# A change to a kernel

A Trainium2 kernel in Tile. Each change is traced through the code before it is run; then its result is given, and at the end why.

## The inputs

From the reference program:

~~~python
D_MODEL = 1024
BATCH = 1
SEQ = 512
DEPTH = 2
N_MIXERS = 2
CONV_CHANNELS = D_MODEL
CONV_WIDTH = 31
HEAD_DIM = 64
HEADS_PER_GROUP = 4
DILATION_PAIRS = ((128, 1), (512, 4), (2048, 16))
N_GROUPS = len(DILATION_PAIRS)
N_HEADS = N_GROUPS * HEADS_PER_GROUP
D_ATTN = N_HEADS * HEAD_DIM
N_BUCKETS = 32
REL_MAX_DISTANCE = 2048
D_FF = -(-8 * D_MODEL // (3 * 256)) * 256
EPS = 1e-6
N_CONV_LAYERS = (DEPTH + 1) // 2
N_ATTN_LAYERS = DEPTH // 2
NEG_INF = -1e30
DEPTH_2 = 1
RET_HEADS = 8
DSA_HEADS = 8
RET_WIDTH = RET_HEADS * HEAD_DIM
DSA_WIDTH = DSA_HEADS * HEAD_DIM
MIX_WIDTH = RET_WIDTH + DSA_WIDTH
IDX_HEADS = 8
IDX_DIM = 64
TOPK_MAX = 256
RET_CHUNK = 128
Q_BLOCK = 128
D_FF_2 = 2816
CONV_WIDTH_2 = 3
ROPE_THETA = 10000.0
IN_SIZES = (RET_WIDTH, RET_WIDTH, RET_WIDTH, RET_WIDTH,
            DSA_WIDTH, HEAD_DIM, HEAD_DIM,
            IDX_HEADS * IDX_DIM, IDX_DIM, IDX_HEADS)
_drawn_inputs = setup_inputs
def setup_inputs(seed=0):
    out = dict(first_inputs(seed))
    for name, value in second_inputs(seed + 1).items():
        if name != "x":
            out[name + "_2"] = value
    return out
def setup_inputs(seed=0):
    import zlib
    import numpy as np
    out = dict(_drawn_inputs(seed))
    spreads = {}
    factors = {'conv_b_pw1': 2.685,
     'conv_ln_b': 3.103,
     'mix_norm_post_2': 3.507,
     'ffn_norm_pre_2': 3.483,
     'ffn_norm_post_2': 5.084,
     'conv_b_2': 7.058}
    for name, (base, spread) in spreads.items():
        noise = np.random.default_rng([zlib.crc32(name.encode()), seed]).standard_normal(out[name].shape)
        drawn = base * np.exp(spread * noise) if base else spread * noise
        out[name] = __import__('jax').numpy.asarray(drawn.astype(out[name].dtype))
    for name, factor in factors.items():
        out[name] = (out[name] * factor).astype(out[name].dtype)
    return out
~~~

## The kernel

This version passes the check below. Parts that the changes do not touch are left out, as marked.

~~~python
import math
import numpy as np
import concourse.bass as bass
import concourse.tile as tile
from concourse import mybir
F32 = mybir.dt.float32
F32R = mybir.dt.float32r
AF = mybir.ActivationFunctionType
ALU = mybir.AluOpType
AX = mybir.AxisListType
PSUM = bass.MemoryType.PSUM
P = 128
T = 512
D = 1024
KD = D // P
FF = 2816
MF = FF // P
HALF = MF // 2
EPS = 1e-6
NEG = -1e30
CW = 31
HD = 64
DIL = ((128, 1), (512, 4), (2048, 16))
NRET = 8
ACC = ALU.add
MUL = ALU.mult
SUB = ALU.subtract
UW = CW - 1 + T + 1
PE_GROUPS = [0, 0, 0, 4, 8, 8, 8, 8]
VEC = {}
def _layout():
    o = 0
    for n, w in (("nm0", 8), ("nf0", 8), ("nm1", 8), ("nf1", 8), ("fin", 8), ("bpw1", 16), ("wdw", 8 * CW), ("wdq", 8 * 32), ("bdw", 8),
                 ("lng", 8), ("lnb", 8), ("bpw2", 8), ("pre2", 8), ("post2", 8), ("fpre2", 8), ("fpost2", 8),
                 ("cw", 3 * 2 * MF), ("cb", 2 * MF)):
        VEC[n] = (o, w)
        o += w
    return o
NV = _layout()
def t5_bucket(dist):
    n = np.maximum(dist, 0)
    nf = np.maximum(n, 1).astype(np.float32)
    large = 16 + (np.log(nf / np.float32(16)) / np.float32(math.log(2048 / 16)) * np.float32(16)).astype(np.int32)
    return np.where(n < 16, n, np.minimum(large, 31))
def const_arrays():
    c = {}
    c["ident"] = np.eye(P, dtype=np.float32)
    c["quad"] = np.ascontiguousarray(np.tile(np.eye(32, dtype=np.float32), (4, 1)))
    c["anti"] = np.ascontiguousarray(np.eye(P, dtype=np.float32)[::-1])
    oh = np.zeros((32, 3, 384), np.float32)
    inv = np.full((4, 3, 384), 8 * NEG, np.float32)
    e = np.arange(383)
    dist = 255 - e
    for g, (w, d) in enumerate(DIL):
        step = 4 if g == 2 else 1
        ok = (dist >= 0) & (dist <= (128 if g == 0 else 127)) & (dist % step == 0)
        b = t5_bucket(dist * d // step)
        for i in np.nonzero(ok)[0]:
            oh[b[i], g, i] = 1.0
            inv[:, g, i] = 0.0
    c["onehot"] = oh
    c["inval"] = inv
    return c
def block2_consts():
    c = {}
    inv = 10000.0 ** (-np.arange(0, HD, 2, dtype=np.float32) / HD)
    ang = np.arange(T, dtype=np.float32)[:, None] * inv[None, :].astype(np.float32)
    cos, sin = np.cos(ang).T.astype(np.float32), np.sin(ang).T.astype(np.float32)
    c["ropeC"] = np.ascontiguousarray(np.tile(cos, (4, 1)))
    c["ropeS"] = np.ascontiguousarray(np.concatenate([-sin, sin, -sin, sin], 0))
    lg = np.log(1.0 - 2.0 ** (-5.0 - np.arange(NRET, dtype=np.float64)))
    pos = np.arange(P)
    diff = pos[None, :] - pos[:, None]
    dec = np.where(diff >= 0, np.exp(lg[:, None, None] * np.maximum(diff, 0)), 0.0) * HD ** -0.5
    order = [0, 2, 4, 6, 1, 3, 5, 7]
    c["decT"] = np.ascontiguousarray(dec[order].transpose(1, 0, 2)).astype(np.float32)
    head = np.arange(P) // HD
    c["bdiag"] = (head[:, None] == head[None, :]).astype(np.float32)
    xi = np.exp(lg[:, None] * (pos + 1.0)[None, :])
    c["xi"] = np.stack([xi[2 * k + head] for k in range(4)], 1).astype(np.float32)
    c["zeta"] = np.ascontiguousarray((np.exp(lg[:, None] * (P - 1.0 - pos)[None, :]) * HD ** -0.5).T).astype(np.float32)
    gc = np.exp(lg * P)
    c["gamC"] = np.stack([gc[2 * k + head] for k in range(4)], 1).astype(np.float32)
    i = np.arange(P)
    c["causal"] = np.where(i[None, :] <= i[:, None], 0.0, 8 * NEG).astype(np.float32)
    return c
def _units_m(w, pad=None):
    k, n = w.shape
    return np.ascontiguousarray(w.reshape(k // P, P, n // P, P).transpose(2, 1, 0, 3)).reshape(n // P, P, k)
def _units_pair(a, b):
    ua, ub = _units_m(a), _units_m(b)
    return np.ascontiguousarray(np.stack([ua, ub], 1)).reshape(-1, P, a.shape[0])
def _units_down(w):
    k, n = w.shape
    blk = w.reshape(2, HALF, P, 2, 512).transpose(0, 3, 1, 2, 4).reshape(2, 2 * HALF // 2, 2, P, 512)
    return np.ascontiguousarray(blk.transpose(0, 1, 3, 2, 4)).reshape(2, HALF, P, 1024)
def _cols(v):
    return np.ascontiguousarray(v.reshape(-1, P).T)
def prep(inp):
    f = lambda n: np.asarray(inp[n])
    a = {}
    a["xT"] = np.ascontiguousarray(f("x")[0].T).reshape(KD, P, T)
    w = f("conv_w_pw1")[0]
    a["w_pw1"] = _units_pair(w[:, :D], w[:, D:])
    a["w_pw2"] = _units_m(f("conv_w_pw2")[0])
    for l in range(2):
        a[f"w_gu{l}"] = _units_pair(f("ffn_w_gate")[l], f("ffn_w_up")[l])
        a[f"w_dn{l}"] = _units_down(f("ffn_w_down")[l])
    w = f("attn_w_qkv")[0]
    qc, kc, vc = w[:, :768], w[:, 768:1536], w[:, 1536:]
    qk = np.concatenate([x[:, g * 256:(g + 1) * 256] for g in range(3) for x in (qc, kc)], 1)
    a["w_qk"] = _units_m(qk)
    v = vc.reshape(2, 4, P, 3, 256).transpose(3, 0, 2, 1, 4)
    a["w_v"] = np.ascontiguousarray(v).reshape(6, P, 1024)
# ... lines 115 to 119 left out
    a["w_f2"] = _units_m(np.concatenate([ik, ak, iq] + qk + [rg, aq], 1))
    a["w_ia"] = np.ascontiguousarray(np.concatenate([iw, av], 1).reshape(KD, P, 72).transpose(1, 0, 2)).reshape(1, P, 576)
    a["w_rv"] = np.ascontiguousarray(rv.reshape(4, 2, P, 512).transpose(0, 2, 1, 3)).reshape(4, P, 1024)
    a["w_out2"] = _units_m(f("w_out_2")[0])
# ... lines 124 to 127 left out
    def put(n, x):
        o, wd = VEC[n]
        vec[:, o:o + wd] = x
# ... lines 131 to 135 left out
    put("bpw1", _cols(f("conv_b_pw1")[0]))
    put("wdw", f("conv_w_dw")[0].reshape(CW, KD, P).transpose(2, 1, 0).reshape(P, -1))
    w = np.concatenate([f("conv_w_dw")[0], np.zeros((1, D), np.float32)], 0)
    put("wdq", w.reshape(8, 4, KD, 4, 32).transpose(1, 4, 2, 3, 0).reshape(P, -1))
    put("bdw", _cols(f("conv_b_dw")[0]))
    put("lng", _cols(f("conv_ln_g")[0]))
    put("lnb", _cols(f("conv_ln_b")[0]))
# ... lines 143 to 153 left out
class Kern:
    def __init__(self, tc, A, O, stop=None):
        self.tc, self.nc, self.A, self.O, self.stop = tc, tc.nc, A, O, stop
        self.NR, self.NH = 3, 5
    def weight_order(self):
        A = self.A
        u = []
        def all_of(n, lo=0, hi=None):
            for i in range(lo, A[n].shape[0] if hi is None else hi):
                u.append(A[n][i])
        all_of("w_pw1")
        all_of("w_pw2")
        def ffn(l):
            for h in range(2):
                all_of(f"w_gu{l}", h * 2 * HALF, (h + 1) * 2 * HALF)
                for i in range(HALF):
                    u.append(A[f"w_dn{l}"][h, i])
        ffn(0)
        all_of("w_qk", 0, 8)
# ... lines 173 to 185 left out
    def start_stream(self):
        self.units = self.weight_order()
        self.upos = 0
        self.ready = []
    def _prep_unit(self):
        if self.upos >= len(self.units):
            return
        src = self.units[self.upos]
# ... lines 194 to 196 left out
        raw = self.wp.tile([P, 1024], F32, tag="raw", name="raw", bufs=self.NR)
        nc.sync.dma_start(raw[:, :n], src)
        h = self.wp.tile([P, 1024], F32R, tag="wh", name="wh", bufs=self.NH)
        nc.scalar.activation(h[:, :n], raw[:, :n], AF.Copy)
        lo = self.wp.tile([P, 1024], F32R, tag="wl", name="wl", bufs=self.NH)
        nc.vector.tensor_tensor(lo[:, :n], raw[:, :n], h.bitcast(F32)[:, :n], op=SUB)
        self.ready.append((h, lo))
    def unit(self):
        self._prep_unit()
        return self.ready.pop(0)
    def v(self, name, i):
        o = VEC[name][0] + i
        return self.vec[:, o:o + 1]
    def tmp(self, name="t", dt=F32, bufs=None, cols=T):
        return self.tp.tile([P, cols], dt, tag=name, name=name, **({} if bufs is None else {"bufs": bufs}))
    def psb(self, shape=None, name="mm"):
        return self.pp.tile(shape or [P, T], F32, tag="mm", name=name, bufs=6)
    def aux(self, shape=None, name="aux"):
        return self.pp.tile(shape or [P, T], F32, tag="aux", name=name, bufs=2)
    def mm3(self, ps, lh, ll, rh, rl, start, stop):
        nc = self.nc
        nc.tensor.matmul(ps, lh, rh, start=start, stop=False)
        nc.tensor.matmul(ps, lh, rl, start=False, stop=False)
        nc.tensor.matmul(ps, ll, rh, start=False, stop=stop)
    def split(self, src, h, l):
        self.nc.scalar.activation(h, src, AF.Copy)
        self.nc.vector.tensor_tensor(l, src, h.bitcast(F32), op=SUB)
    def prod_m(self, nm, rh, rl, evac, first=4, K=KD):
        i = 0
        while i < nm:
            g = first if i == 0 else 1
            ws = [self.unit() for _ in range(g)]
            ps = [self.psb() for _ in range(g)]
            for k in range(K):
                for j in range(g):
                    s = slice(k * P, (k + 1) * P)
                    self.mm3(ps[j], ws[j][0][:, s], ws[j][1][:, s], rh[k], rl[k], k == 0, k == K - 1)
            for j in range(g):
                evac(i + j, ps[j])
            i += g
    def sq_start(self):
        self.sqacc = [None, None]
    def sq_add(self, src, which=0):
        nc = self.nc
        acc = self.sqacc[which]
        s = self.tmp("sq", bufs=2) if acc is not None else self.tmp("sqacc", bufs=2)
        nc.scalar.activation(s, src, AF.Square)
        if acc is None:
            self.sqacc[which] = s
        else:
            nc.gpsimd.tensor_tensor(acc, acc, s, op=ACC)
    def colsum(self, acc, ps):
        for b in range(4):
            self.nc.tensor.matmul(ps[:, b:b + 1], acc[:, b * P:(b + 1) * P], self.ones[:, 0:1], start=True, stop=True)
    def rstd_of(self, ps, n=4, dim=D):
        nc = self.nc
        m = self.sp.tile([P, n], F32, tag="ms", name="ms", bufs=2)
        nc.vector.tensor_scalar(m, ps, 1.0 / dim, EPS, op0=MUL, op1=ACC)
        r = self.sp.tile([P, n], F32, tag="rs", name="rs", bufs=4)
        nc.gpsimd.tensor_tensor(r, m, self.mhalf[:, 0:1].to_broadcast([P, n]), op=ALU.pow)
        return r
    def tok_bcast(self, r, out=None):
        nc = self.nc
        ps = self.aux()
        for b in range(4):
            nc.tensor.matmul(ps[:, b * P:(b + 1) * P], r[:, b:b + 1].to_broadcast([P, P]), self.ident, start=True,
                             stop=True)
        if out is None:
            out = self.tmp("rstdB", bufs=2)
        nc.scalar.activation(out, ps, AF.Copy)
        return out
    def rms_finish(self):
        ps = self.aux()
        self.colsum(self.sqacc[0], ps)
        r = self.rstd_of(ps[:, 0:4])
        return r, self.tok_bcast(r)
    def feed(self, c, gname):
        nc = self.nc
        g = self.v(gname, c)
        h = self.ap.tile([P, T], F32R, tag="xh", name="xh")
        l = self.ap.tile([P, T], F32R, tag="xl", name="xl")
        nc.scalar.activation(h, self.x[c], AF.Copy, scale=g)
        nc.vector.scalar_tensor_tensor(l, self.x[c], g, h.bitcast(F32), op0=MUL, op1=SUB)
        self.xh[c], self.xl[c] = h, l
        self.sq_add(self.x[c])
    def ffn_tail(self, gate, up, mids):
        nc = self.nc
        mid = self.tmp("t")
        nc.vector.tensor_tensor(mid, gate, up, op=MUL)
        h = self.mp.tile([P, T], F32R, tag="mh", name="mh")
        l = self.mp.tile([P, T], F32R, tag="ml", name="ml")
        self.split(mid, h, l)
        mids.append((h, l))
    def ffn(self, chunk_fn, last_fn, first):
        nc = self.nc
        for half in range(2):
            mids = self.mids = []
            self.half = half
            self.prod_m(2 * HALF, self.xh, self.xl, chunk_fn, first=first if half == 0 else 1)
            cur = None
            nb = 0
            for grp in range(2):
                ps = [self.psb() for _ in range(4)]
                for k in range(HALF):
                    if nb % 2 == 0:
                        cur = self.unit()
                    o = (nb % 2) * 512
                    nb += 1
                    for j in range(4):
                        s = slice(o + j * P, o + (j + 1) * P)
                        self.mm3(ps[j], cur[0][:, s], cur[1][:, s], mids[k][0], mids[k][1], k == 0, k == HALF - 1)
                for j in range(4):
                    last_fn(grp * 4 + j, ps[j], half)
    def ffn1_chunk(self, i, ps):
        nc = self.nc
        t = self.tmp("t")
        nc.vector.tensor_tensor(t, ps, self.rB, op=MUL)
        if i % 2 == 0:
            s = self.tmp("sg", bufs=2)
            nc.scalar.activation(s, t, AF.Silu)
            self.gate = s
        else:
            self.ffn_tail(self.gate, t, self.mids)
    def ffn_last(self, after):
        def f(c, ps, half):
            self.nc.vector.tensor_tensor(self.x[c], ps, self.x[c], op=ACC)
            if half == 1:
                after(c)
        return f
    def conv_layer(self):
        nc = self.nc
        tc = self.tc
        with tc.tile_pool(name="conv", bufs=1) as cp:
            a_t, us, self.U, self.W = {}, {}, {}, {}
            def pw1(i, ps):
                c = i // 2
                t = self.tmp("t")
                if i == 0:
                    self.r0, self.rB = self.rms_finish()
                nc.vector.tensor_tensor(t, ps, self.rB, op=MUL)
                if i % 2 == 0:
                    a_t[c] = t
                    return
                s = self.tmp("sg", bufs=2)
                nc.scalar.activation(s, t, AF.Sigmoid, bias=self.v("bpw1", 8 + c))
                u = cp.tile([P, UW], F32, tag="u", name="u", bufs=6)
                nc.vector.memset(u[:, :CW - 1], 0.0)
                nc.vector.memset(u[:, UW - 1:], 0.0)
                nc.vector.scalar_tensor_tensor(u[:, CW - 1:UW - 1], a_t[c], self.v("bpw1", c), s, op0=ACC, op1=MUL)
                us[c] = u
                if PE_GROUPS[c]:
                    self.shifts(c, u, cp)
            self.prod_m(16, self.xh, self.xl, pw1, first=2)
            vs = {}
            self.lsq = []
            for c in range(KD):
                self.dw(c, us[c], cp, vs)
            self.ln(vs, cp)
            def pw2(c, ps):
                nc.vector.scalar_tensor_tensor(self.x[c], ps, self.v("bpw2", c), self.x[c], op0=ACC, op1=ACC)
                self.feed(c, "nf0")
            self.sq_start()
            yh, yl = self.yh, self.yl
            self.prod_m(8, yh, yl, pw2, first=4)
    def shifts(self, c, u, cp):
        nc = self.nc
        scr = self.dp.tile([P, UW], F32, name=f"uscr{c}")
        nc.sync.dma_start(scr, u)
        U = cp.tile([P, 4, UW - 3], F32, tag="U", name="U", bufs=3)
        for s in range(4):
            src = scr[:, s:s + UW - 3].rearrange("(r c) i -> c r i", r=4)
            nc.sync.dma_start(U[32 * s:32 * s + 32], src)
        W = cp.tile([P, 32, 32], F32, tag="W", name="W", bufs=2)
        o = VEC["wdq"][0] + 32 * c
        nc.gpsimd.tensor_tensor(W, self.quad[:, None, :].to_broadcast([P, 32, 32]),
                                self.vec[:, o:o + 32, None].to_broadcast([P, 32, 32]), op=MUL)
        self.U[c], self.W[c] = U, W
    def wtap(self, c, j):
        o = VEC["wdw"][0] + c * CW + j
        return self.vec[:, o:o + 1]
    def dw(self, c, u, cp, vs):
        nc = self.nc
        ng = PE_GROUPS[c]
        vt = cp.tile([P, T], F32, tag=f"v{c}", name=f"v{c}")
        ps = None
        if ng:
            ps = self.psb()
            U, W = self.U[c], self.W[c]
            for g in range(ng):
                for r in range(4):
                    nc.tensor.matmul(ps[32 * r:32 * r + 32, :], W[:, 8 * r + g], U[:, r, 4 * g:4 * g + T], start=g == 0,
                                     stop=g == ng - 1)
        j = 4 * ng
        if j < CW:
            nc.vector.tensor_scalar(vt, u[:, j:j + T], self.wtap(c, j), self.v("bdw", c), op0=MUL, op1=ACC)
            j += 1
            while j < CW:
                nc.vector.scalar_tensor_tensor(vt, u[:, j:j + T], self.wtap(c, j), vt, op0=MUL, op1=ACC)
                j += 1
            if ps is not None:
                nc.vector.tensor_tensor(vt, ps, vt, op=ACC)
        if c == 0:
            pm = self.aux()
            nc.tensor.matmul(pm, self.onesP, vt, start=True, stop=True)
            self.sh = cp.tile([P, T], F32, tag="shift", name="shift")
            nc.scalar.activation(self.sh, pm, AF.Copy, scale=1.0 / P)
        if ng * 4 >= CW:
            nc.vector.scalar_tensor_tensor(vt, ps, self.v("bdw", c), self.sh, op0=ACC, op1=SUB)
        else:
            nc.vector.tensor_tensor(vt, vt, self.sh, op=SUB)
        vs[c] = vt
        q = self.tmp("sq", bufs=2)
        if c == 0:
            q = cp.tile([P, T], F32, tag="qacc", name="qacc")
        nc.scalar.activation(q, vt, AF.Square)
        if c == 0:
            self.qacc = q
            self.vacc = cp.tile([P, T], F32, tag="vacc", name="vacc")
            nc.scalar.activation(self.vacc, vt, AF.Copy)
        elif c < 6:
            nc.gpsimd.tensor_tensor(self.vacc, self.vacc, vt, op=ACC)
            nc.gpsimd.tensor_tensor(self.qacc, self.qacc, q, op=ACC)
        else:
            self.lsq.append((vt, q))
    def ln(self, vs, cp):
        nc = self.nc
        ps = self.aux()
        parts = [(self.vacc, self.qacc)] + self.lsq
        for i in range(2):
            for b in range(4):
                for n, pair in enumerate(parts):
                    nc.tensor.matmul(ps[:, 4 * i + b:4 * i + b + 1], pair[i][:, b * P:(b + 1) * P], self.ones[:, 0:1],
                                     start=n == 0, stop=n == len(parts) - 1)
        st = self.sp.tile([P, 8], F32, tag="lnst", name="lnst")
        nc.vector.tensor_scalar(st, ps[:, 0:8], 1.0 / D, None, op0=MUL)
        m2 = self.sp.tile([P, 4], F32, tag="lnm2", name="lnm2")
        nc.vector.tensor_tensor(m2, st[:, 0:4], st[:, 0:4], op=MUL)
        var = self.sp.tile([P, 4], F32, tag="lnvar", name="lnvar")
        nc.vector.scalar_tensor_tensor(var, st[:, 4:8], EPS, m2, op0=ACC, op1=SUB)
        r = self.sp.tile([P, 4], F32, tag="rs", name="rs", bufs=4)
        nc.gpsimd.tensor_tensor(r, var, self.mhalf[:, 0:1].to_broadcast([P, 4]), op=ALU.pow)
        muB = self.tok_bcast(st[:, 0:4], cp.tile([P, T], F32, name="muB"))
        rB = self.tok_bcast(r, cp.tile([P, T], F32, name="rB2"))
        warm = self.sp.tile([P, 1], F32, name="warm")
        nc.scalar.activation(warm, self.ones, AF.Silu)
        self.yh, self.yl = {}, {}
        for c in range(KD):
            t = self.tmp("t")
            nc.vector.tensor_tensor(t, vs[c], muB, op=SUB)
            nc.vector.tensor_tensor(t, t, rB, op=MUL)
            s = self.tmp("sg", bufs=2)
            nc.scalar.activation(s, t, AF.Silu, scale=self.v("lng", c), bias=self.v("lnb", c))
            h = self.ap.tile([P, T], F32R, tag="xh", name="yh")
            l = self.ap.tile([P, T], F32R, tag="xl", name="yl")
            self.split(s, h, l)
            self.yh[c], self.yl[c] = h, l
    def attn_bias(self, bp):
        nc, A = self.nc, self.A
        rel = bp.tile([32, 12], F32, name="rel")
        nc.scalar.dma_start(rel, A["rel"])
        oh = bp.tile([32, 3, 384], F32, name="onehot")
        nc.scalar.dma_start(oh, A["onehot"])
        inv = bp.tile([4, 3, 384], F32, name="inval")
        nc.scalar.dma_start(inv, A["inval"])
        self.fr = self.dp.tile([12, 384], F32, name="fr")
        for g in range(3):
            ps = self.aux([P, T])
            nc.tensor.matmul(ps[0:4, 0:384], rel[:, g * 4:(g + 1) * 4], oh[:, g], start=True, stop=True)
            f = bp.tile([4, 384], F32, tag="frow", name="frow", bufs=2)
            nc.vector.scalar_tensor_tensor(f, ps[0:4, 0:384], 8.0, inv[:, g], op0=MUL, op1=ACC)
            nc.scalar.dma_start(self.fr[g * 4:(g + 1) * 4, :], f)
    def bias_tiles(self, bp):
        nc, A = self.nc, self.A
        anti = bp.tile([P, P], F32, name="anti")
        nc.gpsimd.dma_start(anti, A["anti"])
        self.bias = []
        for g in range(3):
            lo = 0 if g == 0 else 128
            n = 256 - lo
            bt = bp.tile([P, 4, n], F32, name=f"bias{g}")
            for h in range(4):
                hk = self.tmp("t")
                row = self.fr[g * 4 + h]
                src = bass.AP(row.tensor, row.offset + lo, [[1, P], [1, n]])
                nc.gpsimd.dma_start(hk[:, :n], src)
                ps = self.aux()
                nc.tensor.matmul(ps[:, :n], anti, hk[:, :n], start=True, stop=True)
                nc.vector.tensor_copy(bt[:, h], ps[:, :n])
            self.bias.append(bt)
    def tok_view(self, ap, g):
        return ap.rearrange("(b p) c -> p b c", p=P) if g == 0 else ap.rearrange("(p b) c -> p b c", b=4)
    def perm(self, ap):
        return ap.rearrange("p (i r) -> p r i", r=4)
    def qk_evac(self, g, kind, pair, ps):
        nc = self.nc
        if g == 0:
            nat = self.tmp("t")
            nc.vector.tensor_tensor(nat, ps, self.rB, op=MUL)
        else:
            nat = self.tmp("t")
            nc.vector.tensor_tensor(nat.rearrange("p (r i) -> p r i", r=4), self.perm(ps), self.perm(self.rB), op=MUL)
        bp = self.bp
        out = []
        if kind == 0:
            for hh in range(2):
                a, b = (slice(0, 64), slice(64, 128)) if hh == 0 else (slice(64, 128), slice(0, 64))
                q = bp.tile([P, T], F32R, tag="qs", name="qs", bufs=5)
                nc.scalar.activation(q[a], nat[a], AF.Copy)
                nc.vector.tensor_tensor(q[b], nat[a], q[a].bitcast(F32), op=SUB)
                out.append(q)
            self.qs[g, pair] = out
        else:
            kl = bp.tile([P, T], F32R, tag="kl", name="kl", bufs=2)
            for hh in range(2):
                a, b = (slice(0, 64), slice(64, 128)) if hh == 0 else (slice(64, 128), slice(0, 64))
                kh = bp.tile([P, T], F32R, tag="khh", name="khh", bufs=5)
                nc.scalar.activation(kh[a], nat[a], AF.Copy)
                nc.scalar.activation(kh[b], nat[a], AF.Copy)
                nc.vector.tensor_tensor(kl[a], nat[a], kh[a].bitcast(F32), op=SUB)
                out.append(kh)
            self.ks[g, pair] = (out, kl)
    def scores(self, g, h):
        nc, bp = self.nc, self.bp
        pair, hh = divmod(h, 2)
        q = self.qs[g, pair][hh]
        khs, kl = self.ks[g, pair]
        kh = khs[hh]
        a = slice(0, 64) if hh == 0 else slice(64, 128)
# ... lines 525 to 527 left out
        for t in range(nb):
            ps = self.psb()
            pt = bp.tile([P, T], F32, tag="pr", name="pr", bufs=12)
            tiles.append(pt)
            for i in range(T // per):
                n = t * 2 + i if g == 0 else i
                lo = 128 if (g == 0 and n == 0) else 0
                o = slice(i * per + lo, (i + 1) * per)
                ksl = slice((n - 1) * P + lo, (n + 1) * P) if g == 0 else slice(n * P, (n + 1) * P)
                qsl = slice(n * P, (n + 1) * P)
                nc.tensor.matmul(ps[:, o], q[:, qsl], kh[:, ksl], start=True, stop=False)
                nc.tensor.matmul(ps[:, o], q[a, qsl], kl[a, ksl], start=False, stop=True)
            for i in range(T // per):
                n = t * 2 + i if g == 0 else i
                lo = 128 if (g == 0 and n == 0) else 0
                o = slice(i * per + lo, (i + 1) * per)
                nc.vector.tensor_tensor_reduce(pt[:, o], ps[:, o], self.bias[g][:, h, lo:], 0.125, -3e38, ALU.add, ALU.max,
                                               self.st[:, g, n, 0, h:h + 1])
        nm = self.sp.tile([P, 4], F32, tag="nm", name="nm", bufs=4)
        nc.vector.tensor_scalar(nm, self.st[:, g, :, 0, h], -1.0, None, op0=MUL)
        for t in range(nb):
            for i in range(T // per):
                n = t * 2 + i if g == 0 else i
                lo = 128 if (g == 0 and n == 0) else 0
                o = slice(i * per + lo, (i + 1) * per)
                nc.scalar.activation(tiles[t][:, o], tiles[t][:, o], AF.Exp, bias=nm[:, n:n + 1],
                                     accum_out=self.st[:, g, n, 1, h:h + 1])
        self.prob[g, h] = tiles
    def v_proj(self, g):
        nc = self.nc
        w = [self.unit() for _ in range(2)]
        vt = self.bp.tile([P, 4, 256], F32, tag="vt", name="vt", bufs=2)
        def stat(t, b):
            return t[:, b * P:(b + 1) * P] if g == 0 else self.perm(t)[:, b, :]
        for b in range(4):
            if b % 2 == 0:
                ps = self.psb()
            o = ps[:, (b % 2) * 256:(b % 2) * 256 + 256]
            for k in range(KD):
                wh, wl = w[k // 4]
                s = slice((k % 4) * 256, (k % 4) * 256 + 256)
                xh, xl = stat(self.xh[k], b), stat(self.xl[k], b)
                nc.tensor.matmul(o, xh, wh[:, s], start=k == 0, stop=False)
                nc.tensor.matmul(o, xh, wl[:, s], start=False, stop=False)
                nc.tensor.matmul(o, xl, wh[:, s], start=False, stop=k == KD - 1)
            if b % 2 == 1:
                for i in range(2):
                    nc.scalar.activation(vt[:, b - 1 + i], ps[:, i * 256:(i + 1) * 256], AF.Copy,
                                         scale=self.rperm[g][:, b - 1 + i:b + i])
        self.vt[g] = vt
    def combine(self):
        nc, sp = self.nc, self.sp
        sc = self.dp.tile([T, 24], F32, name="stats")
# ... lines 581 to 583 left out
        cb = sp.tile([P, 2, 4, 24], F32, name="cb")
# ... lines 585 to 587 left out
        m = sp.tile([P, 8, 4], F32, name="cm")
        nc.vector.tensor_tensor(m, c[:, :, 0, 0], c[:, :, 1, 0], op=ALU.max)
        nc.vector.tensor_tensor(m, m, c[:, :, 2, 0], op=ALU.max)
        e = sp.tile([P, 3, 8, 4], F32, name="ce")
# ... lines 592 to 594 left out
        d = sp.tile([P, 3, 8, 4], F32, name="cd")
# ... lines 596 to 599 left out
        rc = sp.tile([P, 8, 4], F32, name="crc")
        nc.vector.reciprocal(rc, d[:, 0])
        self.cw = []
        for g in range(3):
            o = 4 * min(g, 1)
            w = sp.tile([P, 4, 4], F32, name=f"cw{g}")
            nc.vector.tensor_tensor(w, e[:, g, o:o + 4], rc[:, o:o + 4], op=MUL)
            self.cw.append(w)
    def pv(self, g, pair):
        nc, bp = self.nc, self.bp
        cur, prev = [], []
        for hh in range(2):
            tiles = self.prob[g, 2 * pair + hh]
            ps = self.psb()
            for n in range(4):
                src = tiles[n // 2][:, (n % 2) * 256 + 128:(n % 2) * 256 + 256] if g == 0 else tiles[0][:, n * P:(n + 1) * P]
                nc.tensor.transpose(ps[:, n * P:(n + 1) * P], src, self.ident)
            pc = bp.tile([P, T], F32, tag="pT", name="pT", bufs=4)
            nc.scalar.activation(pc, ps, AF.Copy)
            cur.append(pc)
            if g == 0:
                ps = self.psb()
# ... lines 622 to 624 left out
                pc = bp.tile([P, T], F32, tag="pT", name="pT", bufs=4)
                nc.vector.tensor_copy(pc[:, P:], ps[:, P:])
                prev.append(pc)
        po = self.psb()
        v = self.vt[g]
        for n in range(4):
            for hh in range(2):
                h = 2 * pair + hh
                o = po[:, n * P + hh * 64:n * P + hh * 64 + 64]
                two = g == 0 and n > 0
                nc.tensor.matmul(o, cur[hh][:, n * P:(n + 1) * P], v[:, n, h * 64:h * 64 + 64], start=True, stop=not two)
                if two:
                    nc.tensor.matmul(o, prev[hh][:, n * P:(n + 1) * P], v[:, n - 1, h * 64:h * 64 + 64], start=False,
                                     stop=True)
        ob = bp.tile([P, T], F32, tag="ob", name="ob", bufs=2)
        nc.scalar.activation(ob, po, AF.Copy)
        self.ob[g, pair] = ob
    def o_out(self, g, pair):
        nc = self.nc
        ob = self.ob[g, pair]
        w = self.cw[g][:, :, 2 * pair:2 * pair + 2, None].to_broadcast([P, 4, 2, 64])
        obv = ob.rearrange("p (n h d) -> p n h d", n=4, h=2)
        nc.vector.tensor_tensor(obv, obv, w, op=MUL)
# ... lines 648 to 650 left out
        h = self.ap.tile([P, T], F32R, tag="xh", name="oh")
        l = self.ap.tile([P, T], F32R, tag="xl", name="ol")
        if g == 0:
            self.split(pt, h, l)
        else:
            self.split(pt.rearrange("p (r i) -> p r i", r=4), self.perm(h), self.perm(l))
        self.oh[2 * g + pair], self.ol[2 * g + pair] = h, l
    def attention_layer(self):
        nc, tc = self.nc, self.tc
        self.qs, self.ks, self.prob, self.vt, self.oh, self.ol, self.ob = {}, {}, {}, {}, {}, {}, {}
        with tc.tile_pool(name="attn", bufs=1) as bp:
            self.bp = bp
            self.r0, self.rB = self.rms_finish()
            rscr = self.dp.tile([T, 1], F32, name="rscr")
            nc.sync.dma_start(rscr.rearrange("(b p) c -> p b c", p=P), self.r0[:, :, None])
            t = self.sp.tile([P, 4, 1], F32, name="rperm")
# ... lines 667 to 669 left out
            self.st = self.sp.tile([P, 3, 4, 2, 4], F32, name="st")
            def evac(i, ps):
                g, kind, pair = i // 4, (i // 2) % 2, i % 2
                self.qk_evac(g, kind, pair, ps)
            def scores(g):
                for h in range(4):
                    self.scores(g, h)
# ... lines 677 to 694 left out
            def last(c, ps):
                nc.vector.tensor_tensor(self.x[c], ps, self.x[c], op=ACC)
                self.feed(c, "nf1")
            oh, ol = dict(self.oh), dict(self.ol)
            self.prod_m(8, oh, ol, last, first=4, K=6)
    def between(self, c):
        nc = self.nc
        self.sq_add(self.x[c])
        nc.scalar.activation(self.x[c], self.x[c], AF.Copy, scale=self.v("fin", c))
        g = self.v("pre2", c)
        h = self.ap.tile([P, T], F32R, tag="xh", name="xh")
        l = self.ap.tile([P, T], F32R, tag="xl", name="xl")
        nc.scalar.activation(h, self.x[c], AF.Copy, scale=g)
        nc.vector.scalar_tensor_tensor(l, self.x[c], g, h.bitcast(F32), op0=MUL, op1=SUB)
        self.xh[c], self.xl[c] = h, l
        self.sq_add(self.x[c], 1)
    def b2_norm(self):
        nc = self.nc
        ps = self.aux()
# ... lines 714 to 716 left out
        m = self.sp.tile([P, 4], F32, name="b2m")
# ... lines 718 to 720 left out
        self.r12 = self.sp.tile([P, 4], F32, name="r12")
        nc.vector.tensor_tensor(self.r12, r1, r2, op=MUL)
        self.rB = self.tok_bcast(self.r12)
        r1B = self.tok_bcast(r1)
        for c in range(KD):
            nc.gpsimd.tensor_tensor(self.x[c], self.x[c], r1B, op=MUL)
    def slot(self, name="sl", dt=F32):
        return self.bp.tile([P, T], dt, tag="slot", name=name, bufs=26)
    def rope(self, ps, out):
        nc, bp = self.nc, self.bp
        raw = bp.tile([P, T], F32, tag="rp", name="rp", bufs=3)
        nc.scalar.activation(raw, ps, AF.Copy)
        sw = bp.tile([P, T], F32, tag="rp", name="rp", bufs=3)
        for q in range(4):
            o = 32 * (q ^ 1)
            nc.gpsimd.dma_start(sw[32 * q:32 * q + 32, :], raw[o:o + 32, :])
        nc.vector.tensor_tensor(raw, raw, self.cr, op=MUL)
        nc.gpsimd.tensor_tensor(sw, sw, self.sr, op=MUL)
        nc.vector.tensor_tensor(out, raw, sw, op=ACC)
    def stack_q(self, nat):
        nc = self.nc
        out = []
        for hh in range(2):
            a, b = (slice(0, 64), slice(64, 128)) if hh == 0 else (slice(64, 128), slice(0, 64))
            q = self.slot("qs", F32R)
            nc.scalar.activation(q[a], nat[a], AF.Copy)
            nc.vector.tensor_tensor(q[b], nat[a], q[a].bitcast(F32), op=SUB)
            out.append(q)
        return out
    def f2_evac(self, i, ps):
        nc = self.nc
        if i == 0:
# ... lines 753 to 755 left out
            for hh in range(2):
# ... lines 757 to 761 left out
                nc.vector.tensor_tensor(kl[b], nat[a], kh[a].bitcast(F32), op=SUB)
                self.kk.append((kh, kl))
        elif i < 5 or i >= 17:
            nat = self.tmp("t")
            self.rope(ps, nat)
            (self.iq if i < 5 else self.aq).extend(self.stack_q(nat))
        elif i < 13:
            c, k = divmod(i - 5, 2)
            t = self.slot("rqk")
            self.rope(ps, t)
            (self.rk if k else self.rq).append(t)
        else:
            t = self.tmp("t")
            nc.vector.tensor_tensor(t, ps, self.rB, op=MUL)
            s = self.slot("gate")
            nc.scalar.activation(s, t, AF.Silu)
            self.sg.append(s)
    def ia_proj(self):
        nc, bp = self.nc, self.bp
        wh, wl = self.unit()
        ps = self.psb()
        for b in range(4):
            o = ps[:, b * 72:(b + 1) * 72]
            for k in range(KD):
                s = slice(k * 72, (k + 1) * 72)
                xh, xl = self.xh[k][:, b * P:(b + 1) * P], self.xl[k][:, b * P:(b + 1) * P]
                nc.tensor.matmul(o, xh, wh[:, s], start=k == 0, stop=False)
                nc.tensor.matmul(o, xh, wl[:, s], start=False, stop=False)
                nc.tensor.matmul(o, xl, wh[:, s], start=False, stop=k == KD - 1)
        self.iw = bp.tile([P, 4, 8], F32, name="iw")
        self.av = bp.tile([P, 4, 64], F32, name="av")
# ... lines 793 to 796 left out
    def rv_proj(self):
        nc = self.nc
        ps = [self.psb() for _ in range(4)]
        for k in range(KD):
            if k % 2 == 0:
                wh, wl = self.unit()
            s = slice((k % 2) * 512, (k % 2) * 512 + 512)
            for b in range(4):
                xh, xl = self.xh[k][:, b * P:(b + 1) * P], self.xl[k][:, b * P:(b + 1) * P]
                nc.tensor.matmul(ps[b], xh, wh[:, s], start=k == 0, stop=False)
                nc.tensor.matmul(ps[b], xh, wl[:, s], start=False, stop=False)
                nc.tensor.matmul(ps[b], xl, wh[:, s], start=False, stop=k == KD - 1)
        self.rv = []
        for b in range(4):
            v = self.slot("rv")
            nc.scalar.activation(v, ps[b], AF.Copy, scale=self.r12[:, b:b + 1])
            self.rv.append(v)
    def index(self):
        nc, bp = self.nc, self.bp
# ... lines 816 to 818 left out
        for tb in range(1, 4):
            work.append(bp.tile([P, (tb + 1) * P], F32, name=f"isc{tb}"))
        for h in range(8):
            q = self.iq[h]
            for tb in range(1, 4):
                n = (tb + 1) * P
                w = work[tb - 1]
                ps = self.psb()
                nc.tensor.matmul(ps[:, :n], q[:, tb * P:(tb + 1) * P], kh[:, :n], start=True, stop=False)
                nc.tensor.matmul(ps[:, :n], q[:, tb * P:(tb + 1) * P], kl[:, :n], start=False, stop=True)
                r = self.tmp("t")
                nc.scalar.activation(r[:, :n], ps[:, :n], AF.Relu)
# ... lines 831 to 837 left out
        for r in range(16):
            for tb in range(1, 4):
                w = work[tb - 1]
                m8 = self.sp.tile([P, 8], F32, tag="m8", name="m8", bufs=4)
                nc.vector.max(m8, w)
                nc.vector.match_replace(w, m8, w, -3e38)
        for tb in range(1, 4):
            w = work[tb - 1]
            nc.vector.tensor_scalar(w, w, -2.9e38, 8 * NEG, op0=ALU.is_gt, op1=MUL)
            self.sel.append(w)
    def retention(self):
        nc, bp, sp = self.nc, self.bp, self.sp
        R = None
        self.ro = []
        for n in range(4):
# ... lines 853 to 859 left out
            for q in range(2):
                ps = self.psb()
                for i in range(4):
                    a = slice(q * 64, q * 64 + 64)
                    nc.tensor.matmul(ps[:, i * P:(i + 1) * P], self.rk[i][a, tok], self.rq[i][a, tok], start=True, stop=True)
                s = self.slot("sT")
                nc.vector.tensor_tensor(s, ps, self.decT[:, 4 * q:4 * q + 4].rearrange("p h c -> p (h c)"), op=MUL)
                sT.append(s)
            if n < 3:
                pk = self.psb()
# ... lines 870 to 875 left out
                for c in range(4):
                    s = slice(c * P, (c + 1) * P)
                    nc.tensor.matmul(pst[:, s], kz[:, s], self.rv[n][:, s], start=True, stop=True)
            po = self.psb()
            for c in range(4):
                s = slice(c * P, (c + 1) * P)
                if n > 0:
                    nc.tensor.matmul(po[:, s], rqx[:, s], R[:, s], start=True, stop=False, skip_group_check=True)
                for h in (2 * c, 2 * c + 1):
                    nc.tensor.matmul(po[:, h * HD:(h + 1) * HD], sT[h % 2][:, c * P:(c + 1) * P],
                                     self.rv[n][:, h * HD:(h + 1) * HD], start=n == 0, stop=True, skip_group_check=True)
            if n < 3:
                Rn = self.slot("R")
# ... lines 889 to 894 left out
                R = Rn
# ... lines 896 to 898 left out
            ss = sp.tile([P, 8], F32, tag="rss", name="rss", bufs=2)
# ... lines 900 to 902 left out
            nc.vector.tensor_tensor(o.rearrange("p (h d) -> p h d", h=8), po.rearrange("p (h d) -> p h d", h=8),
                                    rs[:, :, None].to_broadcast([P, 8, HD]), op=MUL)
            self.ro.append(o)
    def mix_out(self, o, n, base, gate):
        nc = self.nc
# ... lines 908 to 921 left out
    def dsa_s(self, tb):
# ... lines 923 to 925 left out
        m = sp.tile([P, 8], F32, tag="dm", name="dm", bufs=2)
        den = sp.tile([P, 8], F32, tag="dden", name="dden", bufs=2)
        nm = sp.tile([P, 8], F32, tag="dnm", name="dnm", bufs=2)
        pr = []
        for h in range(8):
            q = self.aq[h]
            ps = self.psb()
            nc.tensor.matmul(ps[:, :n], q[:, tb * P:(tb + 1) * P], kh[:, :n], start=True, stop=False)
            nc.tensor.matmul(ps[:, :n], q[:, tb * P:(tb + 1) * P], kl[:, :n], start=False, stop=True)
            p = self.slot("pr")
            nc.vector.tensor_tensor_reduce(p[:, :n], ps[:, :n], self.sel[tb], 0.125, -3e38, ALU.add, ALU.max, m[:, h:h + 1])
            nc.vector.tensor_scalar(nm[:, h:h + 1], m[:, h:h + 1], -1.0, None, op0=MUL)
            nc.scalar.activation(p[:, :n], p[:, :n], AF.Exp, bias=nm[:, h:h + 1], accum_out=den[:, h:h + 1])
            pr.append(p)
        rd = sp.tile([P, 8], F32, tag="drd", name="drd", bufs=2)
        nc.vector.reciprocal(rd, den)
# ... lines 942 to 962 left out
    def mix2(self):
        nc, tc, A = self.nc, self.tc, self.A
        with tc.tile_pool(name="mix2", bufs=1) as bp:
            self.bp = bp
            for nme, at, shape in (("decT", "decT", [P, 8, P]), ("xi", "xi", [P, 4, P]), ("zeta", "zeta", [P, 8]),
                                   ("gamC", "gam", [P, 4]), ("bdiag", "bdiag", [P, P]), ("causal", "causal", [P, P]), ("ropeC", "cr", [P, T]),
                                   ("ropeS", "sr", [P, T])):
                t = bp.tile(shape, F32, name=nme)
# ... lines 971 to 987 left out
            for c in range(KD):
                self.oh[c] = self.ap.tile([P, T], F32R, tag="xh", name="oh")
                self.ol[c] = self.ap.tile([P, T], F32R, tag="xl", name="ol")
            nxt = self.dsa_s(0)
            for n in range(4):
                self.mix_out(self.ro[n], n, 0, True)
            for tb in range(4):
                cur = nxt
# ... lines 996 to 998 left out
            if self.stop in ("ret", "att"):
                for c in range(KD):
                    k = c % 4 + (4 if self.stop == "att" else 0)
                    nc.vector.tensor_tensor(self.x[c], self.oh[k].bitcast(F32), self.ol[k].bitcast(F32), op=ACC)
# ... lines 1003 to 1005 left out
            def last(c, ps):
                y = self.slot("y")
                nc.scalar.activation(y, ps, AF.Copy)
                self.sq_add(ps)
                ys[c] = y
            self.prod_m(8, self.oh, self.ol, last, first=4)
            r, rB = self.rms_finish()
            self.sq_start()
            for c in range(KD):
                self.post(c, ys[c], rB, "post2")
                self.feed(c, "fpre2")
    def post(self, c, y, rB, g):
        nc = self.nc
        nc.vector.scalar_tensor_tensor(y, y, self.v(g, c), rB, op0=MUL, op1=MUL)
        nc.vector.tensor_tensor(self.x[c], self.x[c], y, op=ACC)
    def ffn2(self):
        nc, tc = self.nc, self.tc
        with tc.tile_pool(name="mid2", bufs=11) as self.mp, tc.tile_pool(name="y2", bufs=8) as yp:
# ... lines 1024 to 1026 left out
            def chunk(i, ps):
                m = self.half * HALF + i // 2 + (MF if i % 2 else 0)
                cw = self.vec[:, VEC["cw"][0] + 3 * m:VEC["cw"][0] + 3 * m + 3]
                pad = yp.tile([P, 2 + T], F32, tag="pad", name="pad", bufs=2)
                nc.vector.memset(pad[:, 0:2], 0.0)
                nc.vector.tensor_tensor(pad[:, 2:], ps, self.rB, op=MUL)
                t = self.tmp("t")
                nc.scalar.activation(t, pad[:, 0:T], AF.Identity, scale=cw[:, 0:1], bias=self.v("cb", m))
                nc.vector.scalar_tensor_tensor(t, pad[:, 1:T + 1], cw[:, 1:2], t, op0=MUL, op1=ACC)
                nc.vector.scalar_tensor_tensor(t, pad[:, 2:T + 2], cw[:, 2:3], t, op0=MUL, op1=ACC)
# ... lines 1037 to 1042 left out
            def last(c, ps, half):
                if half == 0:
                    ys[c] = yp.tile([P, T], F32, name="y")
                    nc.scalar.activation(ys[c], ps, AF.Copy)
                else:
                    nc.vector.tensor_tensor(ys[c], ps, ys[c], op=ACC)
                    self.sq_add(ys[c])
            self.ffn(chunk, last, 4)
            r, rB = self.rms_finish()
            for c in range(KD):
                self.post(c, ys[c], rB, "fpost2")
                nc.sync.dma_start(self.O["outT"][c], self.x[c])
    def start(self):
        nc, A = self.nc, self.A
        self.vec = self.cp.tile([P, NV], F32, name="vec")
        nc.sync.dma_start(self.vec[:, 0:8], A["vec"][:, 0:8])
        self.ones = self.cp.tile([P, 1], F32, name="ones")
        nc.vector.memset(self.ones, 1.0)
        self.onesP = self.cp.tile([P, P], F32, name="onesP")
        nc.vector.memset(self.onesP, 1.0)
        self.mhalf = self.cp.tile([P, 1], F32, name="mhalf")
# ... lines 1064 to 1067 left out
        for c in range(KD):
            t = self.cp.tile([P, T], F32, name=f"x{c}")
            nc.sync.dma_start(t, A["xT"][c])
            self.x.append(t)
            self.feed(c, "nm0")
            if c < 2:
# ... lines 1074 to 1077 left out
        self.ident = self.cp.tile([P, P], F32, name="ident")
        nc.gpsimd.dma_start(self.ident, A["ident"])
        self.quad = self.cp.tile([P, 32], F32, name="quad")
        nc.gpsimd.dma_start(self.quad, A["quad"])
    def dump(self):
        for c in range(KD):
            self.nc.scalar.dma_start(self.O["outT"][c], self.x[c])
    def run(self):
        tc, nc = self.tc, self.nc
        with tc.tile_pool(name="const", bufs=1) as self.cp, tc.tile_pool(name="w", bufs=1) as self.wp, \
                tc.tile_pool(name="act", bufs=8) as self.ap, tc.tile_pool(name="tmp", bufs=3) as self.tp, \
                tc.tile_pool(name="small", bufs=1) as self.sp, tc.tile_pool(name="ps", bufs=1, space=PSUM) as self.pp, \
                tc.tile_pool(name="dram", bufs=1, space=bass.MemoryType.DRAM) as self.dp:
# ... lines 1091 to 1095 left out
            with tc.tile_pool(name="b0", bufs=1) as bp:
                self.attn_bias(bp)
            with tc.tile_pool(name="mid", bufs=12) as self.mp:
# ... lines 1099 to 1106 left out
            with tc.tile_pool(name="mid1", bufs=12) as self.mp:
# ... lines 1108 to 1116 left out
_NAMES = ["x", "norm_mix", "norm_ffn", "final_norm", "conv_w_pw1", "conv_b_pw1", "conv_w_dw", "conv_b_dw", "conv_ln_g",
# ... lines 1118 to 1120 left out
def kernel(**inputs):
# ... lines 1122 to 1126 left out
    for name, a in laid.items():
        a = np.ascontiguousarray(a)
        arrays[f"in_{name}_dram"] = a
        A[name] = nc.dram_tensor(f"in_{name}_dram", a.shape, mybir.dt.from_np(a.dtype), kind="ExternalInput").ap()
    out = nc.dram_tensor("out_0_dram", (KD, P, T), F32, kind="ExternalOutput").ap()
# ... lines 1132 to 1137 left out
~~~

## The check

Each version is built for the chip and then run in the instruction-level simulator with its race detector on. The run must end, and the outputs must be finite and agree with the reference within bounds. A version can fail by a data race, a semaphore race, a deadlock, NaN or inf, wrong values, a read of memory that it has not written, or a refusal by the build. The simulator fills memory that was never written with NaN and refuses most reads of bytes that still belong to an earlier tile. Tile gives a tile its slot at its first write; tiles of one tag take their slots in the order in which the code first writes them, while other ready work may be reordered; a deadlock over slots is found when the kernel is built. The race detector takes semaphore waits and drains, with what follows from them, as order. Queue order serves between TensorE's matmuls and transposes, except in the row-tile case below; on another engine it does not order a compute instruction's write after an earlier compute instruction's read, whatever the distance. It also counts as data races, when nothing orders them, two engines on one PSUM bank and 32-partition quadrant, reads included; two matmuls from different row tiles of one tiling mode into one bank and quadrant; and two Pool instructions in which different Q7 cores both read or both write the same 16 partitions, the cores being counted from each operand's start partition. A wait on an engine's compute instruction covers its earlier compute instructions. Most reads of SBUF or PSUM bytes last written under another tensor's name are refused, padding included.

## Change 1, to the kernel above

~~~diff
--- before.py
+++ after.py
@@ -26,7 +26,7 @@
 MUL = ALU.mult
 SUB = ALU.subtract
 UW = CW - 1 + T + 1
-PE_GROUPS = [0, 0, 0, 4, 8, 8, 8, 8]
+PE_GROUPS = [8, 0, 0, 2, 6, 8, 8, 8]
 VEC = {}
 def _layout():
     o = 0
@@ -346,10 +346,11 @@
                 us[c] = u
                 if PE_GROUPS[c]:
                     self.shifts(c, u, cp)
+                if c == 2:
+                    self.dw(0, us[0], cp, vs)
+            vs = {}
             self.prod_m(16, self.xh, self.xl, pw1, first=2)
-            vs = {}
-            self.lsq = []
-            for c in range(KD):
+            for c in range(1, KD):
                 self.dw(c, us[c], cp, vs)
             self.ln(vs, cp)
             def pw2(c, ps):
@@ -396,11 +397,12 @@
             if ps is not None:
                 nc.vector.tensor_tensor(vt, ps, vt, op=ACC)
         if c == 0:
+            nc.scalar.activation(vt, ps, AF.Identity, bias=self.v("bdw", c))
             pm = self.aux()
             nc.tensor.matmul(pm, self.onesP, vt, start=True, stop=True)
             self.sh = cp.tile([P, T], F32, tag="shift", name="shift")
             nc.scalar.activation(self.sh, pm, AF.Copy, scale=1.0 / P)
-        if ng * 4 >= CW:
+        if c > 0 and ng * 4 >= CW:
             nc.vector.scalar_tensor_tensor(vt, ps, self.v("bdw", c), self.sh, op0=ACC, op1=SUB)
         else:
             nc.vector.tensor_tensor(vt, vt, self.sh, op=SUB)
@@ -413,20 +415,19 @@
             self.qacc = q
             self.vacc = cp.tile([P, T], F32, tag="vacc", name="vacc")
             nc.scalar.activation(self.vacc, vt, AF.Copy)
-        elif c < 6:
+        elif c < KD - 1:
             nc.gpsimd.tensor_tensor(self.vacc, self.vacc, vt, op=ACC)
             nc.gpsimd.tensor_tensor(self.qacc, self.qacc, q, op=ACC)
         else:
-            self.lsq.append((vt, q))
+            self.lsq = (vt, q)
     def ln(self, vs, cp):
         nc = self.nc
         ps = self.aux()
-        parts = [(self.vacc, self.qacc)] + self.lsq
-        for i in range(2):
-            for b in range(4):
-                for n, pair in enumerate(parts):
+        for n, pair in enumerate(((self.vacc, self.qacc), self.lsq)):
+            for i in range(2):
+                for b in range(4):
                     nc.tensor.matmul(ps[:, 4 * i + b:4 * i + b + 1], pair[i][:, b * P:(b + 1) * P], self.ones[:, 0:1],
-                                     start=n == 0, stop=n == len(parts) - 1)
+                                     start=n + i + b == 0, stop=n == 1, skip_group_check=True)
         st = self.sp.tile([P, 8], F32, tag="lnst", name="lnst")
         nc.vector.tensor_scalar(st, ps[:, 0:8], 1.0 / D, None, op0=MUL)
         m2 = self.sp.tile([P, 4], F32, tag="lnm2", name="lnm2")
~~~

### Trace

1. Hunks in order.
 - H1: `PE_GROUPS` becomes [8,0,0,2,6,8,8,8]. It alters which chunks call `shifts` (U bufs=3, W bufs=2, scr DRAM tiles) and how many taps go to TensorE.
 - H2: `dw(0)` moves into `pw1` at `c == 2`. `vs = {}` moves ahead of `prod_m`, the list `self.lsq` goes, and the later loop starts at 1. Touches tag "mm", "aux", v0, shift, qacc, vacc.
 - H3: ScalarE writes vt from ps with Identity and bias `bdw` for c == 0.
 - H4: the fused evacuation is restricted to c > 0, so chunk 0 takes the `else` subtract.
 - H5: chunks 1 to 6 accumulate on gpsimd; only chunk 7 is held in `self.lsq`, now a tuple.
 - H6: `ln` orders its matmuls part by part in one aux bank, with start only on the first.

2. H1, tap arithmetic. "wdq" is laid out for all 8 chunks: partition 32s+ch, column 32c + 8r + g, tap 4g+s. `W[:, 8 * r + g]` is therefore the right 32x32 diagonal for c=0 too. The U row length is UW-3 = 543-3 = 540. At g=7 the read is 28:540, which ends exactly at the row. For ng=8 the taps are 0..31, and tap 31 is the appended zero row; its u element at column 542 is written by `nc.vector.memset(u[:, UW - 1:], 0.0)`. For ng=2, j starts at 8 and DVE does taps 8..30. For ng=6, j starts at 24 and DVE does 24..30. In both cases `tensor_tensor(vt, ps, vt, op=ACC)` adds the PE share, and bdw enters once through the first `tensor_scalar`. The sums are complete.

3. H2, closure and timing. Is `vs` bound when `pw1` first uses it? `vs = {}` runs before `self.prod_m(16, ...)`, so the closure finds it. Even i returns early, so `if c == 2` runs only at i=5, once. By then us[0] was stored at i=1, and `self.shifts(0, ...)` set U[0] and W[0] at i=1. The loop `range(1, KD)` then covers 1..7, so every chunk is handled exactly once.

4. Operands of shifts(0). `self.quad` is loaded by a gpsimd DMA in `start`, and `self.vec` is also filled there. The loads of the later vec columns are in left-out lines; these same columns of "wdq" and "bdw" belong to one tile, and the chunk-3 slice of the same table was already read from `pw1`. Tile orders reads behind earlier-coded writes. The code before `conv_layer` in `run` is not printed, but nothing printed places those loads after it.

5. Could slots deadlock? Orders of first write:
 - mm (6 slots): pw1_0..pw1_5, dw0, pw1_6..pw1_15, dw3, dw4, dw5, dw6, dw7, pw2.
 - U (3): U0, U3, U4, U5, U6, U7.
 - W (2): W0, W3, W4, W5, W6, W7.
 - u (6): u0..u7.
 First trips: dw0's bank is index 6 and needs pw1_0's evacuation, which needs only rB and a "t" slot. It then needs U0 and W0, whose slots are free at once. pw1_6 follows and depends on nothing of dw0 except first-write order. Middle: U5 needs U0 released, by dw0's matmuls, which need no later pw1 chunk. W4 needs W0 released, likewise. U6 needs U3, and W5 needs W3, both through dw3. dw3's bank is index 17 and needs index 11 (pw1_10) evacuated, and pw1_15 first written; pw1_15 is index 16 and needs pw1_9 evacuated.

6. Do those pw1 evacuations depend on U or W? The evacuation is `tensor_tensor(t, ps, self.rB)`, with t from 3 slots. An odd chunk frees two t's once u is written. u6 can take u0's slot: with ng=8, `dw(0)` no longer reads u0, and only the scr DMA does, so it frees early. u7 can take u5's slot: with ng=8, u5 too is read only by its scr DMA. So pw1_15 finishes without U5, U6 or any W after W0, dw3 follows, and then U6, W5, dw4, U7, W6, dw5, W7, dw6, dw7. Each arrow points forward; no cycle.

7. Could the sync queue hold a raw weight load behind a U6 DMA that waits for dw3? The raw loads for pw1_14 and pw1_15 come in code before shifts(6), since `unit` calls `_prep_unit` for a later unit before it pops; only later raw loads come after it, while U6 waits for dw3, which must follow pw1_15. Ready work may be taken ahead, so the raw loads go first while U6 has no slot. The new arrangement adds U5 behind dw0, and dw0 sits before pw1_6 on TensorE with its inputs already issued; that dependency does not reach forward.

8. aux (2 slots). Order: the two of `rms_finish` at i=0, pm in dw0, then the one in `ln`, then two `tok_bcast`. pm needs the first aux freed by `rstd_of`, which rB already followed. Closed by `self.rB = self.rms_finish()` at i=0. In dw0, `self.tmp("sq")` for c=0 is replaced before any write, so it takes no slot under the first-write rule.

9. H3 legality. ps is fully written by 4 quadrants x 8 groups, each with K=128 rows, so there are no distinct row tiles; the start at g==0 clears only its own quadrant, per the Trainium skill's PSUM page. ScalarE reads PSUM fp32 with a [P,1] SBUF bias: legal. Does anything read v0 before it is written? With j=32 the DVE branch is skipped, and the Identity activation writes all 512 columns before `matmul(pm, self.onesP, vt)`. The bank is read only by ScalarE after the matmuls, an order Tile makes.

10. H4. For c=0, `tensor_tensor(vt, vt, self.sh, op=SUB)` gives conv + bdw - sh. For c=5,6,7 the fused form gives ps + bdw - sh. Chunks 1 to 4 subtract sh from vt. All chunks share one shift, so LayerNorm is unaffected. sh is written in dw0, ahead of every other use.

11. H5. vacc and qacc start from chunk 0 and gain 1..6; chunk 7 is in lsq: 8 chunks total. "sq" has 2 slots; q7 is held until the `ln` matmuls, and q6 frees after its gpsimd add. The next "sq" writer is the feed in pw2, later than `ln`. Gpsimd operands are all SBUF, at partition 0, so each Q7 core keeps its own 16 partitions. Consecutive dependent in-place adds carry Tile's waits.

12. H6, written-bits. Matmul (n,i,b)=(0,0,0) has start=True: it clears the bits over the bank in all four quadrants (M=128) and writes column 0. (0,0,1) with start=False writes column 1, whose bit is clear, so it overwrites; so do columns 2..7. In the second part, (1,0,0) has start=False and bit 0 set: it adds, and so on to (1,1,3) at column 7. No second start clears anything. This is the idiom the Trainium skill gives on its PSUM page: `first_mm` only on the first matmul, with disjoint columns. Does stale aux content leak? The cleared bits make the first touch an overwrite. `tensor_scalar` reads only ps[:, 0:8], all eight written. `skip_group_check=True` is an argument already used in `retention`. TensorE starts and completes matmuls in program order, and Tile keeps the overlapping-bank writes of one tensor in order. If the scheduler moved (0,0,1) ahead of the starting matmul, its bit would be cleared and the second part would overwrite; but Tile's dependency tracking is at bank level, which holds these on one queue in code order.

13. Space. No tag gains a buffer or a size in the conv pool; only one more DRAM tile, uscr0, appears. SBUF does not grow.

14. Weighing. No value, space or slot fault was found. The riskiest new access is the start=False first writes to columns 1..7 in `ln`, closed by `start=n + i + b == 0` clearing the whole bank first. The next is dw0 inside `pw1`, closed by U0 and W0 being issued at i=1. The remaining risk is scheduler order around slots. The forecast is that the version passes.

Verdict before the run: it passes the check (chance of passing: 86 in 100).

### Result

The version passed the check.

## Why change 1 passed

A near version read memory that it had not written, or went out of bounds:

~~~text
RuntimeError: Attempt to read data for sbuf tensor v0_427 (id: 91) accessed memory that's uninitialized
~~~

From that version to this one:

~~~diff
--- before.py
+++ after.py
@@ -398,9 +398,10 @@
                 nc.vector.tensor_tensor(vt, ps, vt, op=ACC)
         if c == 0:
+            nc.scalar.activation(vt, ps, AF.Identity, bias=self.v("bdw", c))
             pm = self.aux()
             nc.tensor.matmul(pm, self.onesP, vt, start=True, stop=True)
             self.sh = cp.tile([P, T], F32, tag="shift", name="shift")
             nc.scalar.activation(self.sh, pm, AF.Copy, scale=1.0 / P)
-        if ng * 4 >= CW:
+        if c > 0 and ng * 4 >= CW:
             nc.vector.scalar_tensor_tensor(vt, ps, self.v("bdw", c), self.sh, op0=ACC, op1=SUB)
         else:
~~~

With `PE_GROUPS[0]` now 8, `dw` sets `j = 4 * ng` = 32. The test `if j < CW` (CW = 31) fails, so none of the VectorE tap instructions writes v0. Chunk 0 also cannot use the fused evacuation as its first write, because that line subtracts `self.sh`, and `self.sh` is itself computed from `vt` by `nc.tensor.matmul(pm, self.onesP, vt, ...)`. The line that keeps this right is `nc.scalar.activation(vt, ps, AF.Identity, bias=self.v("bdw", c))`: it writes all 512 columns of v0 from the bank before the matmul reads them. The condition `c > 0 and ng * 4 >= CW` then sends chunk 0 to `tensor_tensor(vt, vt, self.sh, op=SUB)`, so the bias enters once.

The near version lacks that activation, and its message names `v0_427` as uninitialized. The first reader of v0 in code order is the `onesP` matmul, so that is likely the refused read; the message does not name the instruction. The rule that decides it, that most reads of never-written memory are refused, comes from the check and the message.

The other delicate place is `ln`: one start at `n + i + b == 0` clears the bank's bits, and columns 1 to 7 overwrite at first touch, as the Trainium skill's PSUM page describes.

On a chip. No chip run of this version is shown, and a pass in the simulator leaves that open.

The trace in hindsight. Step 9 decided it: the DVE branch is skipped at j=32 and the Identity write precedes the `onesP` matmul. Step 5 lists "W0, W3, W4, W5, W6, W7" and U the same; these agree with the new `PE_GROUPS`. Step 8 holds, its remark that in dw0 `self.tmp("sq")` is replaced before any write included. "The next "sq" writer is the feed in pw2" in step 11 is right with a limit: pw2's c=0 feed creates "sqacc", and "sq" is first written at c=1. Step 12's last clause on bank-level order rests on Tile's tracking within a tensor; the pass agrees. Steps 4 and 7 rested on left-out lines or on assumed reordering; the passing build settles the slot doubts, and the passing run the load-order doubt.

To carry over. When a tap count moves wholly to TensorE, check that the branch which first wrote the SBUF result still runs, or that another line writes the tile before its first reader, above all where the fused write itself depends on a value computed from that tile.
